# A change to a kernel

A Trainium2 kernel in raw Bass. Each change is traced through the code before it is run; then its result is given, and at the end why.

## The inputs

From the reference program:

~~~python
D_MODEL = 1024
BATCH = 1
SEQ = 512
DEPTH = 1
DEC_BATCH = 8
DEC_SEQ = 4
PAST_LEN = 4096
PAGE_SIZE = 128
SB_HEADS = 8
SB_HEAD_DIM = 64
SB_WIDTH = SB_HEADS * SB_HEAD_DIM
SB_Q_BLOCK = 128
SB_BIAS_INIT = -6.0
HG_HEADS = 8
HG_DK = 64
HG_DV = 64
HG_WIDTH_K = HG_HEADS * HG_DK
HG_WIDTH_V = HG_HEADS * HG_DV
HG_CHUNK = 32
N_GROUPS = 4
EXPERTS_PER_GROUP = 8
N_EXPERTS = N_GROUPS * EXPERTS_PER_GROUP
TOP_K = 2
D_FF_EXPERT = 512
MOE_BLOCK = 64
RMS_EPS = 1e-6
D_IN = 3 * SB_WIDTH + 2 * HG_WIDTH_K + 2 * HG_WIDTH_V + 2 * D_MODEL
kernel_name = "hybrid_stickbreak_hgrn2_hmoe_step"
_drawn_inputs = setup_inputs
def setup_inputs(seed: int = 0) -> dict:
    key = jax.random.key(seed)
    ks = jax.random.split(key, 24)
    f32 = jnp.float32
    n_pages = PAST_LEN // PAGE_SIZE
    n_used = DEC_BATCH * n_pages
    n_pool = n_used + n_used // 4
    def nrm(k, shape, scale):
        return jax.random.normal(k, shape, f32) * scale
    return {
        "x_prompt": nrm(ks[0], (BATCH, SEQ, D_MODEL), 1.0),
        "x_sample": nrm(ks[1], (DEC_BATCH, DEC_SEQ, D_MODEL), 1.0),
        "cache_k": nrm(ks[2], (DEPTH, n_pool, PAGE_SIZE, SB_HEADS, SB_HEAD_DIM), 1.0),
        "cache_v": nrm(ks[3], (DEPTH, n_pool, PAGE_SIZE, SB_HEADS, SB_HEAD_DIM), 1.0),
        "page_table": jax.random.permutation(ks[4], n_pool)[:n_used].reshape(DEC_BATCH, n_pages).astype(jnp.int32),
        "state_hgrn": nrm(ks[5], (DEPTH, DEC_BATCH, HG_HEADS, HG_DK, HG_DV), 0.5),
        "norm1_w": 1.0 + nrm(ks[6], (DEPTH, D_MODEL), 0.01),
        "w_in": nrm(ks[7], (DEPTH, D_MODEL, D_IN), D_MODEL ** -0.5),
        "q_norm_w": 1.0 + nrm(ks[8], (DEPTH, SB_HEAD_DIM), 0.01),
        "k_norm_w": 1.0 + nrm(ks[9], (DEPTH, SB_HEAD_DIM), 0.01),
        "sb_bias": SB_BIAS_INIT + nrm(ks[23], (DEPTH, SB_HEADS), 0.1),
        "lb_logits": nrm(ks[10], (DEPTH + 1, HG_WIDTH_K), 0.1),
        "hg_norm_w": 1.0 + nrm(ks[11], (DEPTH, HG_DV), 0.01),
        "w_branch_a": nrm(ks[12], (DEPTH, SB_WIDTH, D_MODEL), SB_WIDTH ** -0.5),
        "w_branch_b": nrm(ks[13], (DEPTH, HG_WIDTH_V, D_MODEL), HG_WIDTH_V ** -0.5),
        "w_out": nrm(ks[14], (DEPTH, D_MODEL, D_MODEL), D_MODEL ** -0.5),
        "norm2_w": 1.0 + nrm(ks[15], (DEPTH, D_MODEL), 0.01),
        "w_group_router": nrm(ks[16], (DEPTH, D_MODEL, N_GROUPS), D_MODEL ** -0.5),
        "b_group_router": nrm(ks[17], (DEPTH, N_GROUPS), 0.01),
        "w_expert_router": nrm(ks[18], (DEPTH, D_MODEL, N_EXPERTS), D_MODEL ** -0.5),
        "b_expert_router": nrm(ks[19], (DEPTH, N_EXPERTS), 0.01),
        "w_gate_exp": nrm(ks[20], (DEPTH, N_EXPERTS, D_MODEL, D_FF_EXPERT), D_MODEL ** -0.5),
        "w_up_exp": nrm(ks[21], (DEPTH, N_EXPERTS, D_MODEL, D_FF_EXPERT), D_MODEL ** -0.5),
        "w_down_exp": nrm(ks[22], (DEPTH, N_EXPERTS, D_FF_EXPERT, D_MODEL), D_FF_EXPERT ** -0.5),
    }
def setup_inputs(seed=0):
    import zlib
    import numpy as np
    out = dict(_drawn_inputs(seed))
    spreads = {}
    factors = {'norm1_w': 2.885,
     'q_norm_w': 8.0,
     'k_norm_w': 5.229,
     'sb_bias': 13.775,
     'hg_norm_w': 7.348,
     'norm2_w': 3.977,
     'b_group_router': 41.04,
     'b_expert_router': 3.963}
    for name, (base, spread) in spreads.items():
        noise = np.random.default_rng([zlib.crc32(name.encode()), seed]).standard_normal(out[name].shape)
        drawn = base * np.exp(spread * noise) if base else spread * noise
        out[name] = jnp.asarray(drawn.astype(out[name].dtype))
    for name, factor in factors.items():
        out[name] = (out[name] * factor).astype(out[name].dtype)
    return out
~~~

## The kernel

This version passes the check below. Parts that the changes do not touch are left out, as marked.

~~~python
from contextlib import ExitStack
import concourse.bass as bass
from concourse import mybir
F32 = mybir.dt.float32
I32 = mybir.dt.int32
U32 = mybir.dt.uint32
ALU = mybir.AluOpType
ACT = mybir.ActivationFunctionType
P = 128
D = 1024
KD = D // P
SEQ = 512
NB = 8
TQ = 4
TS = NB * TQ
T = SEQ + TS
TH = T // 2
NT = 5
ROWS = [P] * 4 + [TS]
H = 8
DH = 64
# ... lines 22 to 32 left out
NE = 32
NG = 4
EG = NE // NG
FF = 512
FJ = FF // P
BLK = 64
KMAX = T // BLK
NOVF = 2 * T // BLK
NBLK = NE + NOVF
SCALE = float(DH) ** -0.5
# ... lines 43 to 48 stand in the diff
    return isinstance(b, int) and b == 0
class Chain:
    def __init__(self, eng, sem):
        self.eng, self.sem, self.n, self.base = eng, sem, 0, 0
    def __call__(self, ins):
        ins.then_inc(self.sem, 1)
        self.n += 1
    def wait(self):
        self.eng.wait_ge(self.sem, self.base + self.n)
def hybrid_step(nc, a):
    ctx = ExitStack()
    with ctx:
# ... lines 61 to 63 left out
        def S(name):
            if name not in signals:
                signals[name] = ctx.enter_context(nc.semaphore(name))
            return signals[name]
        ps = ctx.enter_context(nc.psum_tensor("ps", [P, 8, 512], F32))
        xg_dram = nc.dram_tensor("expert_rows", [NBLK * BLK, D], F32).ap()
        yg_dram = nc.dram_tensor("expert_outs", [NBLK * BLK, D], F32).ap()
        ident = sb("ident", [P, P])
        ones = sb("ones", [P, P])
        tri_ge = sb("tri_ge", [P, P])
        headones = sb("headones", [P, P])
        mask_lt = sb("mask_lt", [P, P])
# ... lines 76 to 88 left out
        eps = sb("eps", [P, 1])
        ss = sb("ss", [P, 8])
        rstd = sb("rstd", [P, 8])
        ss2 = sb("ss2", [P, 8])
        rstd2 = sb("rstd2", [P, 8])
# ... lines 94 to 96 left out
        h2 = mixers[:, 0:NT * D].rearrange("p (a b) -> p a b", a=NT)
        ARENA = 42240
        arena = sb("arena", [P, ARENA])
        def carve(off, *dims):
            n = 1
            for d in dims:
                n *= d
            assert off + n <= ARENA, (off, dims)
            v = arena[:, off:off + n]
            if len(dims) == 2:
                v = v.rearrange("p (a b) -> p a b", a=dims[0])
            if len(dims) == 3:
                v = v.rearrange("p (a b c) -> p a b c", a=dims[0], b=dims[1])
            return v
        def flat(v):
            return v.rearrange("p a b -> p (a b)")
# ... lines 113 to 160 left out
        mrg = carve(4096, KD, T)
        m_sa = carve(9092, 2, T)
        m_sb = carve(10180, 2, T)
        wab = [carve(0, CT, D), carve(28672, CT, D)]
        x2 = carve(32768, NT, D)
        gw = [[carve(19200 + 4096 * i + 2048 * e, KD, 256) for e in range(2)] for i in range(2)]
        WO_PARTS = [(12288, 6), (37888, 2)]
        wo = [arena[:, o + D * k:o + D * k + D] for o, n in WO_PARTS for k in range(n)]
# ... lines 169 to 176 stand in the diff
        m_hr = carve(M0 + 4096, 2, FF)
        m_h = carve(M0 + 5120, 2, FJ, BLK)
        m_y = carve(M0 + 5632, 2, D)
        wgv = [carve(0, KD, FF), carve(12288, KD, FF)]
# ... lines 181 to 187 stand in the diff
        x_tok = [a["x_prompt"][0, P * i:P * i + P, :] for i in range(4)] + [
            a["x_sample"].rearrange("b q d -> (b q) d")]
        w_in = a["w_in"][0].rearrange("(p k) n -> p k n", k=KD)
        w_br = [a[n][0].rearrange("(c p) n -> p c n", p=P) for n in ("w_branch_a", "w_branch_b")]
        CHUNKS = [("cols", qT), ("cols", kT), ("rows", vtok), ("cols", hqT), ("rows", ftok), ("rows", itok),
                  ("cols", gT)]
        JOBS = [(c, j) for c, (kind, _) in enumerate(CHUNKS) for j in range(4 if kind == "cols" else NT)]
        CHUNK_END = [max(n for n, (c, _) in enumerate(JOBS) if c == cc) + 1 for cc in range(len(CHUNKS))]
# ... lines 196 to 200 left out
        def each(v, n):
            return v.rearrange("p (a b) -> p a b", a=n)
        def diag3(off):
            return each(arena[:, off:off + 1536], 3)[:, :, 0:P]
        ps_attn = ps[:, 0:3, :].rearrange("p b c -> p (b c)")[:, 0:AZ]
        ps_h2 = ps[:, 4:6, :].rearrange("p b (k m) -> p (b k) m", k=4)
        kout_flat = kout.rearrange("p a b -> p (a b)")
        a_z_off, a_L_off = A0, A0 + 8960
        taken = [0]
# ... lines 210 to 225 stand in the diff
        block = ctx.enter_context(nc.Block())
        @block.sync
        def _(sp):
# ... lines 229 to 231 left out
            for c in range(len(CHUNKS)):
# ... lines 233 to 235 left out
                if c == 5:
# ... lines 237 to 239 left out
                    sp.dma_start(a["new_v_sample"][0].rearrange("b q h d -> (b q) (h d)"),
                                 vtok[0:TS, 4, :]).then_inc(S("rows_stored"), 16)
# ... lines 242 to 244 left out
                    sp.dma_start(a["new_k_sample"][0].rearrange("b q h d -> (b q) (h d)"),
                                 kout[0:TS, 4, :]).then_inc(S("rows_stored"), 16)
            def pages_of(n):
# ... lines 248 to 250 left out
                _, values = nc.values_load_multi_w_load_instructions(
# ... lines 252 to 294 left out
            for i in range(NT):
                sp.dma_start(x2[0:ROWS[i], i, :], x_tok[i]).then_inc(S("x_again"), 16)
# ... lines 297 to 299 left out
            for o, n in WO_PARTS:
                sp.dma_start(each(arena[:, o:o + D * n], n), w_out[:, k:k + n]).then_inc(S("w_out"), 16)
# ... lines 302 to 318 left out
            def down_weights(n):
                u = n % 2
                if n >= 2:
# ... lines 322 to 328 stand in the diff
            sp.wait_ge(S("h2_scattered"), 32 * NT)
            sp.wait_ge(S("logits"), NT)
            for n in range(NE):
# ... lines 332 to 338 left out
            novf = sp.value_load(tab[0:1, NOVF:NOVF + 1], min_val=0, max_val=NOVF)
            with sp.Fori(0, NOVF) as i:
                e = sp.value_load(tab[0:1, bass.ds(i, 1)], min_val=0, max_val=NE - 1)
# ... lines 342 to 353 left out
            for i in range(NT):
                sp.wait_ge(S("y_rows"), i + 1)
                dst = a["y_prompt"][0, P * i:P * i + P, :] if i < 4 else a["y_sample"].rearrange("b q d -> (b q) d")
                sp.dma_start(dst, x2[0:ROWS[i], i, :]).then_inc(S("rows_stored"), 16)
# ... lines 358 to 360 left out
        def _(pool):
# ... lines 362 to 370 left out
            chain.wait()
# ... lines 372 to 386 left out
            chain.wait()
# ... lines 388 to 396 left out
            chain.wait()
# ... lines 398 to 400 left out
            pool.dma_start(xg_dram[0:full * P, :].rearrange("(n p) d -> p n d", p=P),
                           flat(ybT)[:, 0:D].unsqueeze(1).to_broadcast([P, full, D])).then_inc(S("rows_zeroed"), 16)
# ... lines 403 to 405 left out
            pool.dma_start(extra, flat(ybT)[0:BLK, 0:D].unsqueeze(1).to_broadcast([BLK, NOVF, D])
                           ).then_inc(S("rows_zeroed"), 16)
            pool.wait_ge(S("attn_values"), H)
            nc.gpsimd.memset(flat(state[:, 0]), 0.0).then_inc(S("states_zero"), 1)
# ... lines 410 to 423 left out
            pool.wait_ge(S("x2"), 1)
            chain(nc.gpsimd.iota(gcol_i, pattern=[[1, NG], [0, EG]], base=0, channel_multiplier=0))
            chain(nc.gpsimd.iota(ecol_i, pattern=[[1, NE]], base=0, channel_multiplier=0))
            chain.wait()
            nc.gpsimd.tensor_copy(gcol, gcol_i).then_inc(S("counters"), 1)
# ... lines 429 to 435 stand in the diff
                            ap=slot_i[0:ROWS[i], 2 * i + k:2 * i + k + 1].bitcast(U32), axis=0),
                        in_=h2[0:ROWS[i], i, :], in_offset=None).then_inc(S("h2_scattered"), 16)
            pool.wait_ge(S("extra_table"), 1)
            novf = pool.value_load(tab[0:1, NOVF:NOVF + 1], min_val=0, max_val=NOVF)
# ... lines 440 to 443 left out
            for i in range(NT):
                for k in range(2):
                    pool.indirect_dma_start(
                        out=yg[0:ROWS[i], 2 * i + k, :], out_offset=None, in_=yg_dram,
                        in_offset=bass.IndirectOffsetOnAxis(
                            ap=slot_i[0:ROWS[i], 2 * i + k:2 * i + k + 1].bitcast(U32), axis=0)
                    ).then_inc(S(f"y_gathered_{i}"), 16)
        @block.tensor
        def _(pe):
            mm = nc.tensor.matmul
            turn = nc.tensor.transpose
            pe.wait_ge(S("constants"), 1)
            for i, r in enumerate(ROWS):
                pe.wait_ge(S("x_normed"), i + 1)
                for kk in range(2):
# ... lines 459 to 461 left out
                    for c in range(4):
                        cols = xt[0:r, i, :].rearrange("p (m k) -> p k m", k=KD)[:, 4 * kk + c, :]
# ... lines 464 to 551 left out
            def new_scores():
                pe.wait_ge(S("q_blocks"), 1)
                pe.wait_ge(S("projection_out"), len(JOBS))
                for c in range(CT):
                    own = qblk_of(0, 0, c)
                    own = bass.AP(own.tensor, own.offset,
# ... lines 558 to 560 left out
            def new_sums():
# ... lines 562 to 564 left out
                for sg in range(NSET):
                    for c in range(CT):
                        own = n_L[0:TS, 64 * c + 32 * sg:64 * c + 32 * sg + 32]
# ... lines 568 to 692 left out
            def hgrn(k):
# ... lines 694 to 726 left out
                elif k < 21:
                    if k == 18:
                        out_of_scores(4, 0, 0)
                        out_of_scores(4, 1, CT * TS).then_inc(S("hg_out"), 1)
# ... lines 731 to 734 left out
            def branch_product(m, e):
# ... lines 736 to 740 left out
                for k in range(KD if e < 2 else CT):
                    for hf in range(2):
                        cols = slice(TH * hf, TH * hf + TH)
# ... lines 744 to 781 left out
            pe.wait_ge(S("decoded"), NSET)
            for m in range(KD):
                for e in range(0 if m else 2, 4):
# ... lines 785 to 833 stand in the diff
            mm(ps[:, 5, NE + 1:NE + 2], ones[0:NE, :], r_ov[0:NE, 0:1], start=True, stop=True
               ).then_inc(S("list_sums"), 1)
            pe.wait_ge(S("extra_after"), 1)
            mm(ps[:, 4, 0:NOVF], ones[0:NE, :], r_ind[0:NE, :], start=True, stop=True).then_inc(S("list_sums"), 1)
            def rows_to_cols(n):
# ... lines 839 to 842 left out
                for k in range(KD):
                    cols = xg[0:BLK, u, :].rearrange("p (m k) -> p k m", k=KD)[:, k, :]
                    last = turn(ps[:, 0, BLK * k:BLK * k + BLK], cols, ident[0:BLK, 0:BLK])
                last.then_inc(S("rows_turned"), 1)
            def gate_up(n):
# ... lines 848 to 854 left out
                for k in range(KD):
                    mm(ps[0:BLK, 1 + u, :], xgT[:, u, k, :], wgv[u][:, k, :], start=k == 0, stop=k == KD - 1)
                    last = mm(ps[BLK:P, 1 + u, :], xgT[:, u, k, :], wuv[u][:, k, :], start=k == 0, stop=k == KD - 1)
                last.then_inc(S("gate_up"), 1)
            def turn_hidden(n):
                u = n % 2
                pe.wait_ge(S("hidden"), n + 1)
                cols = m_hr[0:BLK, u, :].rearrange("p (m j) -> p j m", j=FJ)
# ... lines 863 to 887 left out
            with pe.Fori(0, NOVF) as i:
                with pe.If(i < novf):
                    pe.wait_ge(S("extra_loaded"), (i + 1) * 64)
                    pe.sem_inc(S("pe_passed"), 1)
                    for k in range(KD):
                        cols = xg[0:BLK, 0, :].rearrange("p (m k) -> p k m", k=KD)[:, k, :]
# ... lines 894 to 902 left out
                    cols = m_hr[0:BLK, 0, :].rearrange("p (m j) -> p j m", j=FJ)
# ... lines 904 to 916 left out
        def _(act):
            fn = nc.scalar.activation
            def load(dst, src, signal):
                act.dma_start(dst, src).then_inc(S(signal), 16)
# ... lines 921 to 933 left out
            def projection_out(n):
# ... lines 935 to 940 left out
                else:
                    r = ROWS[j]
                    func, scale = (ACT.Exp, -1.0) if dst is ftok else (ACT.Copy, 1.0)
                    fn(dst[0:r, j, :], ps[0:r, bank, :], func, scale=scale).then_inc(S("projection_out"), 1)
            def head_roots(m):
                for c in range(CT):
# ... lines 947 to 949 left out
                    fn(each(rs[m][:, c, :], 2), ps[:, 2 * (c % 2):2 * (c % 2) + 2, 0:TH], ACT.Sqrt,
                       scale=1.0 / DH, bias=eps[:, :]).then_inc(S("head_roots"), 1)
# ... lines 952 to 1005 left out
            def hgrn(k):
# ... lines 1007 to 1015 left out
                elif k >= 21:
# ... lines 1017 to 1021 left out
                    fn(rs[2][:, c, :], rs[2][:, c, :], ACT.Exp, scale=-0.5).then_inc(S("head_roots"), 1)
                    if c == 0:
                        act.wait_ge(S("ib"), NB)
                        fn(flat(gs), flat(gT), ACT.Exp, scale=-1.0).then_inc(S("g_parts"), 1)
                    elif c < 3:
                        act.wait_ge(S("g_parts"), c)
                        if c == 1:
                            fn(flat(gs), flat(gs), ACT.Ln, bias=1.0).then_inc(S("g_parts"), 1)
                        else:
                            fn(flat(gs), flat(gs), ACT.Exp, scale=-1.0).then_inc(S("g_parts"), 1)
            def keys_out(n):
                for j in (0, 2):
# ... lines 1034 to 1036 left out
                    fn(d_kt[:, n % 2, :, P * j:P * j + P], each(ps[:, TURN, :], CT), ACT.Copy).then_inc(S("kT_act"), 1)
            def softplus_parts(m):
# ... lines 1039 to 1043 left out
                fn(d_z, ps[:, ZB, :], ACT.Identity, scale=SCALE, bias=d_c[:, 0:1]).then_inc(S("set_softplus"), 1)
# ... lines 1045 to 1049 left out
                fn(d_e, d_e, ACT.Exp, scale=-1.0).then_inc(S("set_softplus"), 1)
# ... lines 1051 to 1053 left out
                fn(d_ln, d_e, ACT.Ln, bias=1.0).then_inc(S("set_softplus"), 1)
            def set_weights(m):
                act.wait_ge(S("set_sums"), 2 * m + 2)
                fn(d_e, d_z, ACT.Exp).then_inc(S("set_weights"), 1)
            def weights_out(m):
# ... lines 1059 to 1061 left out
                fn(flat(d_at[:, m % 2]), ps[:, WB, :], ACT.Copy).then_inc(S("weights_out"), 1)
# ... lines 1063 to 1081 left out
            for m in range(KD):
                for e, dst in enumerate((m_sa, m_sb)):
                    act.wait_ge(S("branch_products"), 4 * m + e + 1)
                    if m >= 2:
                        act.wait_ge(S("merged"), m - 1)
                    fn(each(dst[:, m % 2, :], 2), ps[:, 2 * e:2 * e + 2, 0:TH], ACT.Sigmoid).then_inc(S("gates_read"), 1)
# ... lines 1088 to 1118 stand in the diff
                if n >= 2:
                    act.wait_ge(S("hidden"), n - 1)
                fn(m_s[0:BLK, u, :], ps[0:BLK, 1 + u, :], ACT.Silu).then_inc(S("silu"), 1)
            def y_out(n):
# ... lines 1123 to 1126 left out
                fn(m_y[:, u, 0:512], ps[:, 5 + u, :], ACT.Copy).then_inc(S("y_act"), 1)
                act.wait_ge(S("y_act"), n + 1)
                for hf in range(2):
                    act.dma_start(yg_dram[n * BLK:n * BLK + BLK, 512 * hf:512 * hf + 512],
                                  m_y[BLK * hf:BLK * hf + BLK, u, 0:512]).then_inc(S(f"out_stored_{u}"), 16)
# ... lines 1132 to 1139 left out
            novf = act.value_load(tab[0:1, NOVF:NOVF + 1], min_val=0, max_val=NOVF)
            with act.Fori(0, NOVF) as i:
                with act.If(i < novf):
# ... lines 1143 to 1146 left out
                    fn(m_y[0:BLK, 0, 0:512], ps[0:BLK, 5, :], ACT.Copy).then_inc(S("extra_act"), 1)
# ... lines 1148 to 1154 left out
        def _(dve):
            v = nc.vector
            chain = Chain(dve, S("vector_chain"))
            stt = v.scalar_tensor_tensor
# ... lines 1159 to 1167 left out
            for i, r in enumerate(ROWS):
                dve.wait_ge(S("row_roots"), i + 1)
                chain(v.reciprocal(rstd[0:r, i:i + 1], rstd[0:r, i:i + 1]))
                chain.wait()
# ... lines 1172 to 1179 left out
            def head_squares(m, xT):
                if m:
                    dve.wait_ge(S("head_sums"), 4 * m)
                v.tensor_tensor(flat(sq[m]), flat(xT), flat(xT), ALU.mult).then_inc(S("squares"), 1)
            def head_scaled(m, xT, c):
                dve.wait_ge(S("head_roots"), 4 * m + c + 1)
                chain(v.reciprocal(rs[m][:, c, :], rs[m][:, c, :]))
                chain.wait()
# ... lines 1188 to 1317 left out
            def sample_states(b):
                g = each(g_e[:, 0:CT * TS], CT)[:, :, TQ * b + TQ - 1:TQ * b + 2 * TQ:TQ].rearrange("p c b -> p b c")
                dve.wait_ge(S("sample_kv"), b + 2)
                own = state0[:, b:b + 2]
                chain(v.tensor_tensor(own, own, g.unsqueeze(3).to_broadcast([P, 2, CT, 64]), ALU.mult))
                chain.wait()
                own = own.rearrange("p b c k -> p (b c k)")
# ... lines 1325 to 1347 left out
            def hgrn(k):
# ... lines 1349 to 1376 left out
                else:
# ... lines 1378 to 1384 left out
                    elif c == 3:
                        chain.wait()
                        dve.wait_ge(S("heads_normed"), 3 * CT)
                        v.tensor_tensor(flat(ybT), flat(ybT), flat(gs), ALU.mult).then_inc(S("yb"), 1)
            def keys_out(n):
                for j in (1, 3):
# ... lines 1391 to 1393 left out
                    v.tensor_copy(d_kt[:, n % 2, :, P * j:P * j + P], each(ps[:, TURN + 1, :], CT)).then_inc(S("kT_dve"), 1)
            def losses(m):
# ... lines 1396 to 1401 left out
                chain.wait()
                start = d_c[:, 3:4] if m % NGRP else d_c[:, 1 + m // NGRP:2 + m // NGRP]
                v.tensor_tensor_scan(out=d_R[:, ::-1], data0=d_t[:, ::-1], data1=d_ln[:, ::-1], initial=start,
                                     op0=ALU.add, op1=ALU.add).then_inc(S("set_sums"), 1)
                dve.wait_ge(S("set_sums"), 2 * m + 1)
                v.tensor_tensor(d_z, d_z, d_R, ALU.subtract).then_inc(S("set_sums"), 1)
# ... lines 1408 to 1410 left out
            def decoded(sg):
                dve.wait_ge(S("values_turned"), sg + 1)
                for s in range(PER_SET):
                    b = PER_SET * sg + s
                    for e in range(2):
                        hs = slice(64 * e, 64 * e + 64)
                        own = 8 * s + 4 * e
# ... lines 1418 to 1444 left out
            for m in range(KD):
                dve.wait_ge(S("branch_products"), 4 * m + 3)
                dve.wait_ge(S("gates_read"), 2 * m + 2)
                v.tensor_tensor(each(mrg[:, m, :], 2), each(m_sa[:, m % 2, :], 2), ps[:, 4:6, 0:TH], ALU.mult
                                ).then_inc(S("branches_read"), 1)
                dve.wait_ge(S("branch_products"), 4 * m + 4)
                v.tensor_tensor(each(m_sb[:, m % 2, :], 2), each(m_sb[:, m % 2, :], 2), ps[:, 6:8, 0:TH], ALU.mult
                                ).then_inc(S("branches_read"), 1)
# ... lines 1453 to 1559 stand in the diff
                if n >= 2:
                    dve.wait_ge(S("gate_up"), n - 1)
                v.tensor_copy(flat(xgT[:, u]), ps[:, 0, :]).then_inc(S("xg_cols"), 1)
# ... lines 1563 to 1569 left out
            def hidden_cols(n):
# ... lines 1571 to 1574 left out
                v.tensor_copy(flat(m_h[:, u]), ps[:, 7, FJ * BLK * u:FJ * BLK * u + FJ * BLK]).then_inc(S("hidden_cols"), 1)
# ... lines 1576 to 1583 left out
            with dve.Fori(0, NOVF) as i:
                with dve.If(i < novf):
                    dve.wait_ge(S("extra_products"), extra_stage(i, 1))
                    v.tensor_copy(flat(xgT[:, 0]), ps[:, 0, :]).then_inc(S("extra_dve"), 1)
# ... lines 1588 to 1590 left out
                    v.tensor_copy(flat(m_h[:, 0]), ps[:, 7, 0:FJ * BLK]).then_inc(S("extra_dve"), 1)
                    dve.wait_ge(S("extra_products"), extra_stage(i, 4))
                    dve.wait_ge(S("extra_stored"), i * 16 + 16)
                    v.tensor_copy(m_y[0:BLK, 0, 512:D], ps[0:BLK, 6, :]).then_inc(S("extra_dve"), 1)
# ... lines 1595 to 1597 left out
            for i, r in enumerate(ROWS):
# ... lines 1599 to 1601 left out
                stt(out=x2[0:r, i, :], in0=yg[0:r, 2 * i + 1, :], scalar=wts[0:r, 2 * i + 1:2 * i + 2], in1=x2[0:r, i, :],
                    op0=ALU.mult, op1=ALU.add).then_inc(S("y_rows"), 1)
# ... lines 1604 to 1627 left out
~~~

## The check

Each version is built for the chip and then run in the instruction-level simulator with its race detector on. The run must end, and the outputs must be finite and agree with the reference within bounds. A version can fail by a data race, a semaphore race, a deadlock, NaN or inf, wrong values, a read of memory that it has not written, or a refusal by the build. The simulator fills memory that was never written with NaN and refuses most reads of bytes that still belong to an earlier tile. The race detector takes semaphore waits and drains, with what follows from them, as order. Queue order serves between TensorE's matmuls and transposes, except in the row-tile case below; on another engine it does not order a compute instruction's write after an earlier compute instruction's read, whatever the distance. It also counts as data races, when nothing orders them, two engines on one PSUM bank and 32-partition quadrant, reads included; two matmuls from different row tiles of one tiling mode into one bank and quadrant; and two Pool instructions in which different Q7 cores both read or both write the same 16 partitions, the cores being counted from each operand's start partition. A wait on an engine's compute instruction covers its earlier compute instructions. Most reads of SBUF or PSUM bytes last written under another tensor's name are refused, padding included.

## Change 1, to the kernel above

~~~diff
--- before.py
+++ after.py
@@ -43,6 +43,7 @@
 EPS = 1e-6
 BIG = 1e30
 AZ = 1280
+ORDER = [4, 0, 1, 2, 3]
 SB_OFF = [0, 512, 1024, 896]
 SB_LEN = [512, 384, 256, 128]
 def first(b):
@@ -169,8 +170,8 @@
         M0 = 24576
         h2T = carve(M0, 2, KD, P)
         w2r = carve(M0 + 2048, D)
-        wr = carve(M0 + 3072, KD, 36)
-        sqj = carve(M0 + 3360, D)
+        wr = carve(M0 + 3072, KD, 40)
+        sqj = carve(M0 + 3392, D)
         xg = carve(M0, 2, D)
         xgT = carve(M0 + 2048, 2, KD, BLK)
         m_s = carve(M0 + 3072, 2, FF)
@@ -181,7 +182,8 @@
         wuv = [carve(4096, KD, FF), carve(16384, KD, FF)]
         wdv = [carve(8192, FJ, D), carve(20480, FJ, D)]
         yg = carve(0, 2 * NT, D)
-        route = carve(39936, 1536)
+        ROUTE = 2304
+        route = carve(39936, ROUTE)
         tab = sb("tab", [P, 32], I32)
         slot_i = sb("slot_i", [P, 2 * NT], I32)
         wts = sb("wts", [P, 2 * NT])
@@ -210,16 +212,20 @@
         def small(n):
             o = taken[0]
             taken[0] += n
-            assert taken[0] <= 1536
+            assert taken[0] <= ROUTE
             return route[:, o:o + n]
         gcol_i, ecol_i = small(NE).bitcast(I32), small(NE).bitcast(I32)
-        gcol, ecol, r_b36, r_lg = small(NE), small(NE), small(NG + NE), small(NG + NE)
-        r_gl, r_gm, r_gi, r_em, r_ei = small(8), small(8), small(8).bitcast(U32), small(8), small(8).bitcast(U32)
-        r_ng, r_gf, r_ge, r_gs, r_e2, r_gap, r_t1 = (small(k) for k in (1, 1, NG, 1, 1, 1, 1))
-        r_m, r_n, r_el, r_j = small(NE), small(NE), small(NE), small(NE)
-        r_O = small(NE * NT)
-        r_Ok = small(2 * NT * NE).rearrange("p (a b) -> p a b", a=2 * NT)
-        r_rank, r_ov, r_cnt, r_base, r_ind, r_incl = (small(k) for k in (NE * NT, P, P, NE, NOVF, 1))
+        gcol, ecol, r_low, r_tops = small(NE), small(NE), small(NE), small(KMAX)
+        w2c, r_b = small(KD), small(40)
+        r_lg = small(NT * 40).rearrange("p (a b) -> p a b", a=NT)
+        r_gm, r_em = (small(8 * NT).rearrange("p (a b) -> p a b", a=NT) for _ in range(2))
+        r_gi, r_ei = (small(8 * NT).bitcast(U32).rearrange("p (a b) -> p a b", a=NT) for _ in range(2))
+        r_gf, r_ng, r_gap, r_e2, r_gs, r_t1 = (small(NT) for _ in range(6))
+        r_ge = small(NG * NT)
+        r_n, r_el = small(NE), small(NE)
+        r_O, r_S = small(NE * NT), small(NE * NT)
+        r_Ok, r_j = (small(2 * NT * NE).rearrange("p (a b) -> p a b", a=2 * NT) for _ in range(2))
+        r_rank, r_ov, r_cnt, r_more, r_base, r_ind, r_incl = (small(k) for k in (NE * NT, P, 1, KMAX, NE, NOVF, 1))
         r_EI, r_RK, r_BK = small(2 * NT), small(2 * NT), small(2 * NT)
         def extra_stage(i, k):
             return 4 * i + 4 + k
@@ -322,7 +328,7 @@
                     sp.wait_ge(S("down"), n - 1)
                 sp.dma_start(wdv[u], a["w_down_exp"][0, n].rearrange("(p j) d -> p j d", j=FJ)
                              ).then_inc(S(f"w_down_exp_{u}"), 16)
-            sp.wait_ge(S("mixed"), NT)
+            sp.wait_ge(S("mixed"), 2 * NT)
             for n in range(2):
                 gate_up_weights(n)
                 down_weights(n)
@@ -429,7 +435,7 @@
             nc.gpsimd.tensor_copy(ecol, ecol_i).then_inc(S("counters"), 1)
             pool.wait_ge(S("rows_zeroed"), 48)
             pool.wait_ge(S("slots"), 1)
-            for i in range(NT):
+            for i in ORDER:
                 for k in range(2):
                     pool.indirect_dma_start(
                         out=xg_dram, out_offset=bass.IndirectOffsetOnAxis(
@@ -785,49 +791,72 @@
                     branch_product(m, e)
             pe.wait_ge(S("merged"), KD)
             pe.wait_ge(S("w_out"), 16 * len(WO_PARTS))
-            def mix(i):
+            def mix_samples():
+                for k in range(KD):
+                    for j in range(4):
+                        last = mm(ps[32 * j:32 * j + 32, 0, 0:256], mrg[:, k, SEQ:T], wo[k][:, 256 * j:256 * j + 256],
+                                  start=k == 0, stop=k == KD - 1)
+                last.then_inc(S("mixed"), 2)
+            def mix(p, hf, ks):
+                i = ORDER[p]
+                for k in ks:
+                    last = mm(ps[:, 2 * (p % 2) + hf, :], mrg[:, k, P * i:P * i + P], wo[k][:, 512 * hf:512 * hf + 512],
+                              start=k == 0, stop=k == KD - 1)
+                    if k == KD - 1:
+                        last.then_inc(S("mixed"), 1)
+            def turn_x2(p):
+                i = ORDER[p]
                 r = ROWS[i]
-                if i >= 2:
-                    pe.wait_ge(S("x2"), i - 1)
+                pe.wait_ge(S("x2"), 2 * p + 2)
+                if p:
+                    pe.wait_ge(S("x2_cols"), p)
+                    pe.wait_ge(S("x2_cols_act"), p)
                 for k in range(KD):
-                    for hf in range(2):
-                        last = mm(ps[0:r, 2 * (i % 2) + hf, :], mrg[:, k, P * i:P * i + r], wo[k][:, 512 * hf:512 * hf + 512],
-                                  start=k == 0, stop=k == KD - 1)
-                last.then_inc(S("mixed"), 1)
-            def turn_h2(i):
+                    cols = x2[0:r, i, :].rearrange("p (m k) -> p k m", k=KD)[:, k, :]
+                    last = turn(ps[:, 4 + k // 4, P * (k % 4):P * (k % 4) + r], cols, ident[0:r, 0:r])
+                last.then_inc(S("x2_turned"), 1)
+            def router(p):
+                r = ROWS[ORDER[p]]
+                pe.wait_ge(S("x2_cols"), p + 1)
+                pe.wait_ge(S("x2_cols_act"), p + 1)
+                if p == 0:
+                    pe.wait_ge(S("router_weights"), 1)
+                if p >= 2:
+                    pe.wait_ge(S("logits_read"), p - 1)
+                for k in range(KD):
+                    last = mm(ps[0:r, 6, 64 * (p % 2):64 * (p % 2) + 40], h2T[:, p % 2, k, 0:r], wr[:, k, :],
+                              start=k == 0, stop=k == KD - 1)
+                last.then_inc(S("logits"), 1)
+            def listed(p):
+                return r_O[:, NE * ORDER[0]:NE * ORDER[0] + NE] if p == 1 else r_S[:, NE * p:NE * p + NE]
+            def ranks(p):
+                i = ORDER[p]
                 r = ROWS[i]
-                pe.wait_ge(S("h2"), i + 1)
-                if i:
-                    pe.wait_ge(S("h2_cols"), i)
-                for k in range(KD):
-                    cols = h2[0:r, i, :].rearrange("p (m k) -> p k m", k=KD)[:, k, :]
-                    last = turn(ps[:, 4 + k // 4, P * (k % 4):P * (k % 4) + r], cols, ident[0:r, 0:r])
-                last.then_inc(S("h2_turned"), 1)
-            def router(i):
-                r = ROWS[i]
-                pe.wait_ge(S("h2_cols"), i + 1)
-                if i:
-                    pe.wait_ge(S("logits_read"), i)
-                for k in range(KD):
-                    last = mm(ps[0:r, 6, 0:NG + NE], h2T[:, i % 2, k, 0:r], wr[:, k, :], start=k == 0, stop=k == KD - 1)
-                last.then_inc(S("logits"), 1)
-            for i in range(NT + 2):
-                if i < NT:
-                    mix(i)
-                if i == 2:
-                    pe.wait_ge(S("router_inputs"), 80)
-                if i >= 2:
-                    router(i - 2)
-                if 1 <= i <= NT:
-                    turn_h2(i - 1)
-            pe.wait_ge(S("chosen"), NT)
-            for i, r in enumerate(ROWS):
-                for j in range(i + 1):
-                    lhs = mask_lt[0:r, 0:r] if j == i else ones[0:ROWS[j], 0:r]
-                    mm(ps[0:r, 7, NE * i:NE * i + NE], lhs, r_O[0:ROWS[j], NE * j:NE * j + NE], start=j == 0, stop=j == i)
-            for j, r in enumerate(ROWS):
-                last = mm(ps[0:NE, 6, 0:P], r_O[0:r, NE * j:NE * j + NE], ones[0:r, :], start=j == 0, stop=j == NT - 1)
-            last.then_inc(S("list_sums"), 1)
+                pe.wait_ge(S("chosen"), p + 1)
+                last = mm(ps[0:r, 7, NE * i:NE * i + NE], mask_lt[0:r, 0:r], r_O[0:r, NE * i:NE * i + NE],
+                          start=True, stop=p == 0)
+                if p:
+                    last = mm(ps[0:r, 7, NE * i:NE * i + NE], ones[:, 0:r], listed(p), start=False, stop=True)
+                return last
+            mix_samples()
+            for p in range(1, NT):
+                if p >= 2:
+                    pe.wait_ge(S("x2"), 2 * p - 3)
+                mix(p, 0, range(4))
+                turn_x2(p - 1)
+                mix(p, 0, range(4, KD))
+                router(p - 1)
+                if p >= 2:
+                    pe.wait_ge(S("x2"), 2 * p - 2)
+                    ranks(p - 2)
+                mix(p, 1, range(KD))
+            turn_x2(NT - 1)
+            ranks(NT - 2)
+            router(NT - 1)
+            ranks(NT - 1)
+            last = r_O[:, NE * ORDER[-1]:NE * ORDER[-1] + NE]
+            mm(ps[0:NE, 7, 256:257], last, ones[:, 0:1], start=True, stop=False)
+            mm(ps[0:NE, 7, 256:257], listed(NT - 1), ones[:, 0:1], start=False, stop=True).then_inc(S("list_sums"), 1)
             pe.wait_ge(S("extra_blocks"), 1)
             mm(ps[:, 5, 0:NE], r_ov[0:NE, :], mask_lt[0:NE, 0:NE], start=True, stop=True)
             mm(ps[0:NE, 5, NE:NE + 1], tri_le[0:NE, 0:NE], r_ov[0:NE, 0:1], start=True, stop=True)
@@ -1088,31 +1117,35 @@
             act.wait_ge(S("branch_products"), 4 * KD)
             load(w2r[:, :], a["norm2_w"].to_broadcast([P, D]), "router_inputs")
             act.wait_ge(S("merged"), KD)
+            act.wait_ge(S("route_zero"), 1)
+            load(w2c, a["norm2_w"][0].rearrange("(p k) -> p k", k=KD), "router_inputs")
             load(wr[:, :, 0:NG], a["w_group_router"][0].rearrange("(p k) n -> p k n", k=KD), "router_inputs")
-            load(wr[:, :, NG:NG + NE], a["w_expert_router"][0].rearrange("(p k) n -> p k n", k=KD), "router_inputs")
-            act.wait_ge(S("route_zero"), 1)
-            load(r_b36[:, 0:NG], a["b_group_router"].to_broadcast([P, NG]), "router_inputs")
-            load(r_b36[:, NG:NG + NE], a["b_expert_router"].to_broadcast([P, NE]), "router_inputs")
-            def norm2(i):
+            load(wr[:, :, 8:8 + NE], a["w_expert_router"][0].rearrange("(p k) n -> p k n", k=KD), "router_inputs")
+            load(r_b[:, 0:NG], a["b_group_router"].to_broadcast([P, NG]), "router_inputs")
+            load(r_b[:, 8:8 + NE], a["b_expert_router"].to_broadcast([P, NE]), "router_inputs")
+            nc.scalar.preload_act_table_set("natural_log_exp_and_others")
+            def row_scale(p):
+                i = ORDER[p]
                 r = ROWS[i]
-                act.wait_ge(S("x2"), i + 1)
-                if i:
-                    act.wait_ge(S("row_squares"), NT + i)
+                act.wait_ge(S("x2"), 2 * p + 2)
+                if p:
+                    act.wait_ge(S("row_squares"), NT + p)
                 fn(sqj[0:r, :], x2[0:r, i, :], ACT.Square, accum_out=ss2[0:r, i:i + 1]).then_inc(S("row_squares"), 1)
-                act.wait_ge(S("row_inverses"), 1 + i)
-                fn(rstd2[0:r, i:i + 1], rstd2[0:r, i:i + 1], ACT.Sqrt).then_inc(S("row_scales"), 1)
-            def router_exps(i):
-                r = ROWS[i]
-                act.wait_ge(S("group_max"), i + 1)
-                fn(r_ge[0:r, :], r_gl[0:r, 0:NG], ACT.Exp, bias=r_ng[0:r, :], accum_out=r_gs[0:r, :]
-                   ).then_inc(S("group_sum"), 1)
-                act.wait_ge(S("expert_gap"), i + 1)
-                fn(r_e2[0:r, :], r_gap[0:r, :], ACT.Exp).then_inc(S("expert_ratio"), 1)
-            for i in range(NT + 2):
-                if i < NT:
-                    norm2(i)
-                if i >= 2:
-                    router_exps(i - 2)
+                act.wait_ge(S("x2_turned"), p + 1)
+                if p >= 2:
+                    act.wait_ge(S("logits"), p - 1)
+                fn(h2T[:, p % 2, 4:8, 0:r], each(ps[:, 5, :], 4)[:, :, 0:r], ACT.Copy).then_inc(S("x2_cols_act"), 1)
+                act.wait_ge(S("row_squares"), NT + p + 1)
+                fn(rstd2[0:r, i:i + 1], ss2[0:r, i:i + 1], ACT.Ln, scale=1.0 / D, bias=eps[0:r, :]).then_inc(S("row_logs"), 1)
+                act.wait_ge(S("row_logs"), p + 1)
+                fn(rstd2[0:r, i:i + 1], rstd2[0:r, i:i + 1], ACT.Exp, scale=-0.5).then_inc(S("row_scales"), 1)
+            for p in range(NT):
+                row_scale(p)
+            act.wait_ge(S("gaps"), NT)
+            for i, r in enumerate(ROWS):
+                fn(r_ge[0:r, NG * i:NG * i + NG], r_lg[0:r, i, 0:NG], ACT.Exp, bias=r_ng[0:r, i:i + 1],
+                   accum_out=r_gs[0:r, i:i + 1]).then_inc(S("group_sum"), 1)
+            fn(r_e2, r_gap, ACT.Exp).then_inc(S("expert_ratio"), 1)
             def silu(n):
                 u = n % 2
                 act.wait_ge(S("gate_up"), n + 1)
@@ -1453,107 +1486,118 @@
                 dve.wait_ge(S("branches_read"), 2 * m + 2)
                 v.tensor_tensor(mrg[:, m, :], mrg[:, m, :], m_sb[:, m % 2, :], ALU.add).then_inc(S("merged"), 1)
             dve.wait_ge(S("merged"), KD)
-            v.memset(route, 0.0).then_inc(S("route_zero"), 1)
-            dve.wait_ge(S("x_again"), 16 * NT)
-            def norm2(i):
+            chain(v.memset(route, 0.0))
+            chain(v.memset(flat(wr), 0.0))
+            chain.wait()
+            chain(v.memset(r_low, -BIG))
+            chain(v.memset(r_gs, 1.0))
+            v.memset(r_b[:, NG:8], -BIG).then_inc(S("route_zero"), 1)
+            def step(ins):
+                chain(ins)
+                chain.wait()
+            def added(p, hf):
+                dve.wait_ge(S("mixed"), 2 * p + hf + 1)
+                own = x2[:, ORDER[p], 512 * hf:512 * hf + 512]
+                v.tensor_tensor(own, own, ps[:, 2 * (p % 2) + hf, :], ALU.add).then_inc(S("x2"), 1)
+            def samples_added():
+                dve.wait_ge(S("mixed"), 2)
+                for j in range(4):
+                    own = x2[0:TS, 4, 256 * j:256 * j + 256]
+                    last = v.tensor_tensor(own, own, ps[32 * j:32 * j + 32, 0, 0:256], ALU.add)
+                last.then_inc(S("x2"), 2)
+            def x2_cols(p):
+                r = ROWS[ORDER[p]]
+                dve.wait_ge(S("x2_turned"), p + 1)
+                if p >= 2:
+                    dve.wait_ge(S("logits"), p - 1)
+                v.tensor_copy(h2T[:, p % 2, 0:4, 0:r], each(ps[:, 4, :], 4)[:, :, 0:r]).then_inc(S("x2_cols"), 1)
+            def normed(p):
+                i = ORDER[p]
                 r = ROWS[i]
-                dve.wait_ge(S("mixed"), i + 1)
-                v.tensor_tensor(each(x2[0:r, i, :], 2), each(x2[0:r, i, :], 2), ps[0:r, 2 * (i % 2):2 * (i % 2) + 2, :],
-                                ALU.add).then_inc(S("x2"), 1)
-                dve.wait_ge(S("row_squares"), NT + i + 1)
-                chain(v.tensor_scalar(rstd2[0:r, i:i + 1], ss2[0:r, i:i + 1], 1.0 / D, EPS, ALU.mult, ALU.add))
-                chain.wait()
-                v.reciprocal(rstd2[0:r, i:i + 1], rstd2[0:r, i:i + 1]).then_inc(S("row_inverses"), 1)
-                dve.wait_ge(S("row_scales"), 1 + i)
-                dve.wait_ge(S("router_inputs"), 80)
-                dve.wait_ge(S("x2"), i + 1)
+                dve.wait_ge(S("row_scales"), p + 1)
                 stt(out=h2[0:r, i, :], in0=x2[0:r, i, :], scalar=rstd2[0:r, i:i + 1], in1=w2r[0:r, :],
                     op0=ALU.mult, op1=ALU.mult).then_inc(S("h2"), 1)
-            def step(ins):
-                chain(ins)
-                chain.wait()
-            def h2_cols(i):
+            def choose(p):
+                i = ORDER[p]
                 r = ROWS[i]
-                dve.wait_ge(S("h2_turned"), i + 1)
-                if i >= 2:
-                    dve.wait_ge(S("logits"), i - 1)
-                v.tensor_copy(h2T[:, i % 2, :, 0:r], ps_h2[:, :, 0:r]).then_inc(S("h2_cols"), 1)
-            def choose(i):
-                r = ROWS[i]
-                dve.wait_ge(S("logits"), i + 1)
-                g, x = slice(0, r), slice(NG, NG + NE)
-                v.tensor_tensor(r_lg[g, :], ps[g, 6, 0:NG + NE], r_b36[g, :], ALU.add).then_inc(S("logits_read"), 1)
-                dve.wait_ge(S("logits_read"), i + 1)
-                chain(v.memset(r_gl[g, NG:8], -BIG))
-                step(v.tensor_copy(r_gl[g, 0:NG], r_lg[g, 0:NG]))
-                step(v.max(r_gm[g, :], r_gl[g, :]))
-                chain(v.max_index(r_gi[g, :], r_gm[g, :], r_gl[g, :]))
-                v.tensor_scalar(r_ng[g, :], r_gm[g, 0:1], -1.0, None, ALU.mult).then_inc(S("group_max"), 1)
-                chain.wait()
-                step(v.tensor_copy(r_gf[g, :], r_gi[g, 0:1]))
-                step(v.tensor_scalar(r_m[g, :], gcol[g, :], r_gf[g, :], None, ALU.is_equal))
-                chain(v.tensor_scalar(r_n[g, :], r_m[g, :], BIG, -BIG, ALU.mult, ALU.add))
-                step(v.tensor_tensor(r_el[g, :], r_lg[g, x], r_m[g, :], ALU.mult))
-                step(v.tensor_tensor(r_el[g, :], r_el[g, :], r_n[g, :], ALU.add))
-                step(v.max(r_em[g, :], r_el[g, :]))
-                chain(v.max_index(r_ei[g, :], r_em[g, :], r_el[g, :]))
-                v.tensor_tensor(r_gap[g, :], r_em[g, 1:2], r_em[g, 0:1], ALU.subtract).then_inc(S("expert_gap"), 1)
-                chain.wait()
-                step(v.tensor_copy(r_EI[g, 2 * i:2 * i + 2], r_ei[g, 0:2]))
+                g = slice(0, r)
+                x = r_lg[g, i, 8:8 + NE]
+                dve.wait_ge(S("logits"), p + 1)
+                dve.wait_ge(S("row_scales"), p + 1)
+                stt(out=r_lg[g, i, :], in0=ps[g, 6, 64 * (p % 2):64 * (p % 2) + 40], scalar=rstd2[g, i:i + 1], in1=r_b[g, :],
+                    op0=ALU.mult, op1=ALU.add).then_inc(S("logits_read"), 1)
+                dve.wait_ge(S("logits_read"), p + 1)
+                step(v.max(r_gm[g, i, :], r_lg[g, i, 0:8]))
+                step(v.max_index(r_gi[g, i, :], r_gm[g, i, :], r_lg[g, i, 0:8]))
+                step(v.tensor_copy(r_gf[g, i:i + 1], r_gi[g, i, 0:1]))
+                step(stt(out=r_n[g, :], in0=gcol[g, :], scalar=r_gf[g, i:i + 1], in1=r_low[g, :],
+                         op0=ALU.not_equal, op1=ALU.mult))
+                step(v.tensor_tensor(r_el[g, :], r_n[g, :], x, ALU.add))
+                step(v.max(r_em[g, i, :], r_el[g, :]))
+                step(v.max_index(r_ei[g, i, :], r_em[g, i, :], r_el[g, :]))
+                step(v.tensor_copy(r_EI[g, 2 * i:2 * i + 2], r_ei[g, i, 0:2]))
                 for k in range(2):
                     chain(v.tensor_scalar(r_Ok[g, 2 * i + k, :], ecol[g, :], r_EI[g, 2 * i + k:2 * i + k + 1], None, ALU.is_equal))
                 chain.wait()
                 v.tensor_tensor(r_O[g, NE * i:NE * i + NE], r_Ok[g, 2 * i, :], r_Ok[g, 2 * i + 1, :], ALU.add
                                 ).then_inc(S("chosen"), 1)
-                dve.wait_ge(S("group_sum"), i + 1)
-                dve.wait_ge(S("expert_ratio"), i + 1)
-                step(v.tensor_scalar(r_t1[g, :], r_e2[g, :], 1.0, None, ALU.add))
-                step(v.tensor_tensor(r_t1[g, :], r_t1[g, :], r_gs[g, :], ALU.mult))
-                step(v.reciprocal(wts[g, 2 * i:2 * i + 1], r_t1[g, :]))
-                step(v.tensor_tensor(wts[g, 2 * i + 1:2 * i + 2], wts[g, 2 * i:2 * i + 1], r_e2[g, :], ALU.mult))
-            for i in range(NT + 2):
-                if i < NT:
-                    norm2(i)
-                if 1 <= i <= NT:
-                    h2_cols(i - 1)
-                if i == 2:
-                    dve.wait_ge(S("router_inputs"), 80)
-                    dve.wait_ge(S("counters"), 2)
-                if i >= 2:
-                    choose(i - 2)
+                if 0 < p < NT - 1:
+                    dve.wait_ge(S("chosen"), p + 1)
+                    before = r_O[:, NE * ORDER[0]:NE * ORDER[0] + NE] if p == 1 else r_S[:, NE * p:NE * p + NE]
+                    step(v.tensor_tensor(r_S[:, NE * p + NE:NE * p + 2 * NE], before, r_O[:, NE * i:NE * i + NE], ALU.add))
+                chain(v.tensor_scalar(r_ng[g, i:i + 1], r_gm[g, i, 0:1], -1.0, None, ALU.mult))
+                v.tensor_tensor(r_gap[g, i:i + 1], r_em[g, i, 1:2], r_em[g, i, 0:1], ALU.subtract).then_inc(S("gaps"), 1)
+            dve.wait_ge(S("x_again"), 16 * NT)
+            samples_added()
+            dve.wait_ge(S("router_inputs"), 96)
+            v.tensor_tensor(wr, wr, w2c.unsqueeze(2).to_broadcast([P, KD, 40]), ALU.mult).then_inc(S("router_weights"), 1)
+            dve.wait_ge(S("counters"), 2)
+            chain(v.tensor_scalar(r_tops, ecol[:, 0:KMAX], float(BLK), float(BLK), ALU.mult, ALU.add))
+            for p in range(1, NT):
+                x2_cols(p - 1)
+                added(p, 0)
+                normed(p - 1)
+                choose(p - 1)
+                added(p, 1)
+            x2_cols(NT - 1)
+            choose(NT - 1)
+            normed(NT - 1)
             dve.wait_ge(S("list_sums"), 1)
-            step(v.tensor_copy(r_cnt[0:NE, :], ps[0:NE, 6, 0:P]))
-            step(v.tensor_scalar(r_ov[0:NE, :], r_cnt[0:NE, :], float(BLK), None, ALU.is_gt))
-            for k in range(2, KMAX + 1):
-                add = stt(out=r_ov[0:NE, :], in0=r_cnt[0:NE, :], scalar=float(BLK * k), in1=r_ov[0:NE, :],
-                          op0=ALU.is_gt, op1=ALU.add)
-                if k < KMAX:
-                    step(add)
-            add.then_inc(S("extra_blocks"), 1)
+            step(v.tensor_copy(r_cnt[0:NE, :], ps[0:NE, 7, 256:257]))
+            step(v.tensor_tensor(r_more[0:NE, :], r_tops[0:NE, :], r_cnt[0:NE, :].to_broadcast([NE, KMAX]), ALU.is_lt))
+            step(v.tensor_reduce(r_incl[0:NE, :], r_more[0:NE, :], mybir.AxisListType.X, ALU.add))
+            v.tensor_copy(r_ov[0:NE, :], r_incl[0:NE, :].to_broadcast([NE, P])).then_inc(S("extra_blocks"), 1)
             chain(v.tensor_copy(r_rank[:, 0:NE * 4], ps[:, 7, 0:NE * 4]))
-            chain(v.tensor_copy(r_rank[0:TS, NE * 4:NE * 5], ps[0:TS, 7, NE * 4:NE * 5]))
+            step(v.tensor_copy(r_rank[0:TS, NE * 4:NE * 5], ps[0:TS, 7, NE * 4:NE * 5]))
+            pairs = r_Ok.rearrange("p (a b) n -> p a b n", b=2)
+            sums = r_j.rearrange("p (a b) n -> p a b n", b=2)
+            step(v.tensor_tensor(sums, pairs, each(r_rank, NT).unsqueeze(2).to_broadcast([P, NT, 2, NE]), ALU.mult))
+            step(v.tensor_reduce(r_RK, r_j, mybir.AxisListType.X, ALU.add))
             dve.wait_ge(S("list_sums"), 2)
-            chain(v.tensor_copy(r_base[:, :], ps[:, 5, 0:NE]))
-            chain(v.tensor_copy(r_incl[0:NE, :], ps[0:NE, 5, NE:NE + 1]))
-            chain(v.tensor_copy(tab[0:1, NOVF:NOVF + 1], ps[0:1, 5, NE + 1:NE + 2]))
-            chain.wait()
-            v.tensor_scalar(r_ind[0:NE, :], ecol[0:NE, 0:NOVF], r_incl[0:NE, :], None, ALU.is_ge).then_inc(S("extra_after"), 1)
-            for i, r in enumerate(ROWS):
-                for k in range(2):
-                    col = slice(2 * i + k, 2 * i + k + 1)
-                    step(v.tensor_tensor_reduce(r_j[0:r, :], r_Ok[0:r, 2 * i + k, :], r_rank[0:r, NE * i:NE * i + NE], 1.0, 0.0,
-                                                ALU.mult, ALU.add, r_RK[0:r, col]))
-                    step(v.tensor_tensor_reduce(r_j[0:r, :], r_Ok[0:r, 2 * i + k, :], r_base[0:r, :], 1.0, 0.0,
-                                                ALU.mult, ALU.add, r_BK[0:r, col]))
+            step(v.tensor_copy(r_base[:, :], ps[:, 5, 0:NE]))
+            step(v.tensor_tensor(r_j, r_Ok, r_base.unsqueeze(1).to_broadcast([P, 2 * NT, NE]), ALU.mult))
+            step(v.tensor_reduce(r_BK, r_j, mybir.AxisListType.X, ALU.add))
             step(v.tensor_tensor(r_BK, r_BK, r_EI, ALU.subtract))
             step(v.tensor_scalar(r_BK, r_BK, float(BLK), float((NE - 1) * BLK), ALU.mult, ALU.add))
             step(stt(out=r_BK, in0=r_RK, scalar=float(BLK), in1=r_BK, op0=ALU.is_ge, op1=ALU.mult))
             step(v.tensor_tensor(r_RK, r_RK, r_BK, ALU.add))
             step(stt(out=r_RK, in0=r_EI, scalar=float(BLK), in1=r_RK, op0=ALU.mult, op1=ALU.add))
             v.tensor_copy(slot_i[:, :], r_RK).then_inc(S("slots"), 1)
+            chain(v.tensor_copy(r_incl[0:NE, :], ps[0:NE, 5, NE:NE + 1]))
+            chain(v.tensor_copy(tab[0:1, NOVF:NOVF + 1], ps[0:1, 5, NE + 1:NE + 2]))
+            chain.wait()
+            v.tensor_scalar(r_ind[0:NE, :], ecol[0:NE, 0:NOVF], r_incl[0:NE, :], None, ALU.is_ge).then_inc(S("extra_after"), 1)
             dve.wait_ge(S("list_sums"), 3)
             step(v.tensor_scalar(r_ov[0:1, 0:NOVF], ps[0:1, 4, 0:NOVF], float(NE - 1), None, ALU.min))
             v.tensor_copy(tab[0:1, 0:NOVF], r_ov[0:1, 0:NOVF]).then_inc(S("extra_table"), 1)
+            dve.wait_ge(S("group_sum"), NT)
+            dve.wait_ge(S("expert_ratio"), 1)
+            by_choice = wts[:, :].rearrange("p (a b) -> p b a", b=2)
+            step(v.tensor_scalar(r_t1, r_e2, 1.0, None, ALU.add))
+            step(v.tensor_tensor(r_t1, r_t1, r_gs, ALU.mult))
+            step(v.reciprocal(r_t1, r_t1))
+            chain(v.tensor_copy(by_choice[:, 0, :], r_t1))
+            step(v.tensor_tensor(by_choice[:, 1, :], r_t1, r_e2, ALU.mult))
             def cols_out(n):
                 u = n % 2
                 dve.wait_ge(S("rows_turned"), n + 1)
~~~

### Trace

1. Hunks in order.
   - `ORDER` puts sample tile 4 first.
   - `wr` widens to 40 columns and `sqj` moves to M0+3392.
   - `route` grows to 2304 words and its small buffers are redrawn.
   - SP waits `mixed` for 2·NT; Pool scatters in `ORDER`.
   - PE: `mix_samples` (bank 0, four quadrants), `mix` by halves (banks 0 to 3), transposes of x2 (banks 4, 5), logits (bank 6, two column sets), ranks and counts (bank 7).
   - ACT: six router loads, a table preload, `row_scale` with Ln/Exp, and exponentials at the end.
   - DVE: zeroing, additions, `choose`, running sums `r_S`, batched ranks, wts last.

2. Space. Running total of `small`: 64, then gcol to r_tops 168, w2c and r_b 216, r_lg 416, r_gm to r_ei 576, six NT columns 606, r_ge 626, r_n and r_el 690, r_O and r_S 1010, r_Ok and r_j 1650, r_rank 1810, r_ov 1938, r_cnt to r_incl 1997, last three 2027. That is under 2304. 39936+2304 = 42240 = `ARENA`. `x2` ends at 37888 and the second `wo` part at 39936, so neither is touched. Earlier tenants of words 41472 to 42240 are in lines left out; the memset follows `merged` KD.

3. `wr` covers 27648 to 27968 and `sqj` 27968 to 28992. Later `m_s` and `m_hr` overlay them. ACT writes `m_s` after `gate_up`, which follows the `xg` loads, `h2_scattered` and `slots`, so after every router read and every Square. `wab[1]` from 28672 was read by branch products, finished by `merged`. No overlap in time.

4. Semaphore `mixed`: samples give 2, then mix(1..4) gives 8, total 10 = 2·NT. `added(p, hf)` waits 2p+hf+1: 3 and 4 for p=1, 9 and 10 for p=4. Semaphore `x2`: 2 after samples, 2p+2 after `added(p,1)`, 10 at the end. Is an engine increment of 2 legal? The Trainium skill's overview gives compute semaphores steps of 1, while the PSUM and TensorE pages state no such encoding limit. The printed kernel has no other step of 2 on an engine instruction. This stays a small risk of refusal.

5. Banks 0 to 3. mix(2,0) rewrites bank 0, read by `samples_added`, after `x2 >= 1`; the step of 2 sits on the last of the four reads. mix(3,0) rewrites bank 2 after `x2 >= 3`, which is added(1,0). mix(4,1) rewrites bank 3-2=1 after `x2 >= 6`, which is added(2,1). Does the transpose inside the open group of mix(p,0) hurt it? It writes banks 4 and 5, and `start` clears bits only in its own bank and quadrants. The logits and ranks go to 6 and 7. The four groups of `mix_samples` interleave in one bank, but each has its own quadrant, which the PSUM page calls independent.

6. `samples_added` reads `x2[0:TS]` (SBUF, partition 0) and `ps[32*j:...]` (PSUM). Only one SBUF tensor input exists, so the Vector hang rule on two SBUF inputs does not apply; only one input is in PSUM.

7. Banks 4 and 5. `turn_x2(p)` waits `x2_cols >= p` and `x2_cols_act >= p`; DVE reads only bank 4 and ACT only bank 5, both after `x2_turned >= p+1`. h2T slot p%2 is rewritten after `logits >= p-1`, which is router(p-2), its last reader.

8. Bank 6 looks dangerous: router(1) writes columns 64..104 and choose(0) reads columns 0..40, the same bank and quadrants, while for p=1 there is no `logits_read` wait. Is it ordered? router(1) waits `x2_cols >= 2`. DVE issues x2_cols(1) in trip p=2, after choose(0) of trip p=1, and a wait on a compute instruction covers earlier compute instructions of the engine. For router(2), x2_cols(2) follows choose(1); for router(4), the tail's x2_cols(4) follows choose(3). Every read is covered; PE's `logits_read` wait is redundant.

9. Deadlock, trip p=2. PE: mix(2,0) first half, turn_x2(1) on `x2 >= 4` (added(1,1), needing mixed 4 from trip 1), second half, router(1), ranks(0) on chosen 1, mix(2,1). DVE: x2_cols(1), added(2,0) on mixed 5, normed(1), choose(1) on logits 2, added(2,1) on mixed 6. ACT row_scale(1) needs only x2 4 and x2_turned 2. Each need was issued earlier. Trip 1: choose(0) needs router(0), which needs `router_weights`; DVE issues that before the loop, after 96 from six loads, and `counters` needs only `x2 >= 1`. Tail: turn_x2(4) on 10, ranks(3) on chosen 4, router(4), ranks(4) on chosen 5, and DVE runs x2_cols(4), choose(4). No cycle.

10. Initial values. `memset(route)` and `memset(flat(wr))` are waited for before `r_low`, `r_gs`, `r_b[:, NG:8]`. ACT loads after `route_zero`, on the last memset. DVE reads of `r_b` follow through ACT's wait and the 96. Pool's iotas write gcol_i and ecol_i after `x2 >= 1`, later in DVE order than the memset. Padding logits are 0·rstd − 1e30, finite and never the maximum.

11. Routing values. `w2c` and `wr` both use index 8p+k, matching `(m k)` of the transpose. x2·(w2·wr)·rstd + b equals the old logits up to rounding. `(gcol != gf) * -BIG + x` keeps exact values in the group; its eight experts fill `max`. rstd = exp(−0.5·ln(ss/D+eps)); `row_squares >= NT+p+1` and `row_logs` order ss2 and rstd2. The activation page puts exp and ln in one set; availability of `preload_act_table_set` is builder behaviour and cannot be settled here.

12. Ranks and counts. r_S[2] = O4+O0, r_S[3] adds O1, r_S[4] adds O2. ranks(p) adds the sum before p, so ranks are a permutation in `ORDER` and slots stay unique. Rows 32 and up of tile 4 in r_O are zero. The count is O3 + r_S[4]: all tiles. r_S[p] is written in choose(p-1), before the `chosen` increment p+1 that PE awaits. `r_tops` = 64..512, `is_lt` count: same as k=1..8 of `is_gt`. Groups in bank 7 close before the next opens.

13. DVE tail. The r_ov copy reads r_incl and is not chained; r_incl is rewritten later. `list_sums >= 2` depends on PE's wait for `extra_blocks`, so the read is ordered. r_j's second product follows the waited reduce. The 4-D product has the shape of `sample_states`' broadcast. Rewriting r_ov follows `list_sums >= 3`, after PE's reads.

14. h2 and weights. `normed` reads x2 through ACT's `x2 >= 2p+2` and `row_scales`; Pool's scatter waits `slots`, issued after every `normed`. `gaps` covers r_ng, r_gap and r_lg for ACT. r_gs=1 and r_gap=0 keep the unused sample rows finite: t1=2. The accumulator output was rewritten per tile before without a reset, so the seed of 1 in r_gs is not added. wts ends with `step`, ahead of the last DVE reads. SP's `mixed >= 10` covers all reads of mrg and wo.

15. Weighing. No fault is established. The riskiest new access is router(p+1) on bank 6 beside choose(p)'s read, closed by `pe.wait_ge(S("x2_cols"), p + 1)` with DVE's order. What remains is refusal over the increment of 2 or a builder signature, and hidden tenants of the longer `route`. The forecast is a pass.

Verdict before the run: it passes the check (chance of passing: 80 in 100).

### Result

The version passed the check. It also gave the right result on a Trainium2 chip.

## Why change 1 passed

A near version produced NaN or inf:

~~~text
NonfiniteError: arena has 96 nonfinite elements, 15%
~~~

From that version to this one:

~~~diff
--- before.py
+++ after.py
@@ -1491,4 +1491,5 @@
             chain.wait()
             chain(v.memset(r_low, -BIG))
+            chain(v.memset(r_gs, 1.0))
             v.memset(r_b[:, NG:8], -BIG).then_inc(S("route_zero"), 1)
             def step(ins):
~~~

The break is easiest in the unused sample rows of the now batched weights. The code decides it. Tile 4 has 32 rows, so its `accum_out=r_gs[0:r, i:i + 1]` leaves partitions 32 to 127 of column 4 untouched, yet `v.reciprocal(r_t1, r_t1)` runs over all [128, 5]. `chain(v.memset(route, 0.0))` leaves those elements of `r_gs` at 0. `chain(v.memset(r_gs, 1.0))` sets them to 1, so with `r_gap` 0 and `r_e2` = exp(0) = 1, `r_t1` is (1+1)·1 = 2 and its reciprocal 0.5.

The near version lacks only that memset. There `r_t1` is 2·0 = 0 and the reciprocal is infinite. The message fits: 128 − 32 = 96 elements, and 96 of 128·5 = 640 is 15%. It names `arena`, which holds `route`. It does not name the instruction; the reciprocal is the likely source of the infinities. Those weights are not used by the final `stt`, which reads `wts[0:r, ...]`; whether the near version's outputs would be right on a chip was not run.

Order holds too: `r_gs` is set before the `route_zero` increment, and ACT writes it only after waiting for that. The real rows' seed of 1 is replaced, not added to, since the weights came out right.

The trace in hindsight. Step 14 decided it: it named `r_gs`=1, `r_gap`=0 and `t1=2`, though step 15 ranked bank 6 as the riskiest access. Step 10, "ACT loads after `route_zero`", is false for one load: five of six follow it, and the `w2r` load stands before it, harmlessly outside `route`. Step 13, "has the shape of `sample_states`' broadcast", is false: that is [P, 2, CT, 64] with the last dimension broadcast, this is [P, 5, 2, 32] with a middle one. Steps 2 and 15 left earlier tenants of words 41472 to 42240 to left-out lines. The result settles those, the increments of 2, `preload_act_table_set` and the overwriting accumulator output for this kernel.

To carry over. When per-tile arithmetic on `0:r` rows is batched over all 128 partitions, work out what the rows past a short tile hold, and check that a reciprocal there does not meet the zero of an earlier memset.
